# A change to a kernel

A Trainium2 kernel in raw Bass. Each change is traced through the code before it is run; then its result is given, and at the end why.

## The inputs

From the reference program:

~~~python
D_MODEL = 1024
BATCH = 1
SEQ = 512
DEPTH = 2
CHUNK = 64
MEM_LEN = 256
N_A_LAYERS = DEPTH // 2
N_B_LAYERS = DEPTH - N_A_LAYERS
MEM_HEADS = 4
MEM_HEAD_DIM = 64
MEM_W = MEM_HEADS * MEM_HEAD_DIM
MAIN_W = D_MODEL - MEM_W
CONV_W = MAIN_W
CONV_K = 3
DIFF_HEAD_DIM = 64
DIFF_HEADS = MAIN_W // (2 * DIFF_HEAD_DIM)
DIFF_QK = DIFF_HEADS * DIFF_HEAD_DIM
ROPE_DIM = DIFF_HEAD_DIM // 4
ROPE_THETA = 500000.0
D_FF = 4 * D_MODEL
Q_BLOCK = 128
EPS = 1e-6
SUBLN_EPS = 1e-5
DEPTH_2 = 1
D_MIX = D_MODEL
CONV_CH = D_MIX // 2
CONV_GROUPS = 8
CONV_WIDTH = 31
SB_HEADS = 8
SB_HEAD_DIM = 64
SB_WIDTH = SB_HEADS * SB_HEAD_DIM
D_FF_2 = int(math.ceil((8 * D_MODEL / 3) / 256) * 256)
IN_COLS = 2 * CONV_CH + 3 * SB_WIDTH
_drawn_inputs = setup_inputs
def setup_inputs(seed=0):
    out = dict(first_inputs(seed))
    for name, value in second_inputs(seed + 1).items():
        if name != "x":
            out[name + "_2"] = value
    return out
def setup_inputs(seed=0):
    import zlib
    import numpy as np
    out = dict(_drawn_inputs(seed))
    spreads = {}
    factors = {'norm_mlp': 3.811,
     'b_q_norm': 8.0,
     'b_subln': 45.368,
     'kv_norm': 5.144,
     'k_norm': 8.0,
     'mem_norm': 8.0,
     'mem_q_norm': 8.0,
     'mem_k_norm': 8.0,
     'conv_b_2': 22.424,
     'conv_ln_g_2': 117.511,
     'conv_ln_b_2': 200.0,
     'g_pre_mix_2': 8.0,
     'attn_norm_g_2': 64.0,
     'g_post_mix_2': 31.494,
     'g_pre_ffn_2': 24.734,
     'g_post_ffn_2': 34.996}
    for name, (base, spread) in spreads.items():
        noise = np.random.default_rng([zlib.crc32(name.encode()), seed]).standard_normal(out[name].shape)
        drawn = base * np.exp(spread * noise) if base else spread * noise
        out[name] = __import__('jax').numpy.asarray(drawn.astype(out[name].dtype))
    for name, factor in factors.items():
        out[name] = (out[name] * factor).astype(out[name].dtype)
    return out
~~~

## The kernel

This version passes the check below. Parts that the changes do not touch are left out, as marked.

~~~python
import itertools
import math
import numpy as np
import concourse.bass as bass
from concourse import mybir
ALU = mybir.AluOpType
ACT = mybir.ActivationFunctionType
AX = mybir.AxisListType
F32 = mybir.dt.float32
F32R = mybir.dt.float32r
BF16 = mybir.dt.bfloat16
T = 512
D = 1024
EPS = 1e-6
SUBLN_EPS = 1e-5
LAM_INIT = 0.8 - 0.6 * math.exp(-0.3)
N_RAW = 4
N_SPLIT = 3
# ... lines 19 to 22 left out
    parts, at = [], 0
# ... lines 24 to 53 left out
    one = np.ones((128, 128), np.float32)
# ... lines 55 to 63 left out
    def wait_ge(self, sem, value):
        if value > self.met.get(sem.name, 0):
            self.e.wait_ge(sem, value)
            self.met[sem.name] = value
class Chunk:
    def __init__(self, first, ks, n, tiles, at):
        self.first, self.ks, self.n, self.tiles, self.at = first, ks, n, tiles, at
        self.kts = [len(k) for k in ks]
        self.last = first + len(ks) - 1
def build(nc, cols, ins, out):
    sems = {}
    def S(name):
        if name not in sems:
            sems[name] = nc.alloc_semaphore(f"s_{name}")
        return sems[name]
# ... lines 79 to 91 left out
    banks = [nc.alloc_psum_tensor(f"ps{b}", [128, 512], F32) for b in range(8)]
    X = sb([128, 4, D])
# ... lines 94 to 97 left out
    WH = [sb([128, 1024], F32R) for _ in range(N_SPLIT)]
    WL = [sb([128, 1024], F32R) for _ in range(N_SPLIT)]
    CON = sb([128, 2 * 128 + 64])
# ... lines 101 to 103 left out
    MQ, MK = sb([128, 128], BF16), sb([128, 128], BF16)
# ... lines 105 to 113 left out
    ONES = CON[:, 128:256]
# ... lines 115 to 117 left out
        at = [r_off if off is None else off]
# ... lines 119 to 123 left out
        take.at = at
# ... lines 125 to 130 left out
    SL, CH = {}, {}
    n_at = [0]
    def slab(parts, r0, kt, gain=None):
        src, at = [], 0
# ... lines 135 to 139 left out
    def chunk(parts, ks, tiles=4, gain=None):
        first = len(slabs)
# ... lines 142 to 146 left out
    def by(per, rows=8):
# ... lines 148 to 254 left out
    def quarter(l, g, b, a):
        return S(f"db{b}_{a}"), 16 * (4 * l + g + 1)
    def raw_of(i):
        if i in QSLAB:
            l, g, j, a = QSLAB[i]
            _, _, _, _, b, k = order(l, g)[j]
# ... lines 261 to 280 left out
    def sums(job, n=4):
# ... lines 282 to 286 left out
    def attention_steps(slots, u0, every, after=0):
# ... lines 288 to 295 left out
    PLAN_A = [[] for _ in range(38)]
# ... lines 297 to 304 left out
    for i in range(2):
        PLAN_A[9 + 3 * i] += [("qt", 2 + i)]
        PLAN_A[28 + i] += [("na", "k", 1, i)]
        PLAN_A[30 + i] += [("nb", "k", 1, i)]
        PLAN_A[32 + i] += [("kt", 1, i)]
    HEADS = (4, 5, 0, 1, 2, 3)
# ... lines 311 to 316 stand in the diff
        PLAN_B[4 + t].append(("turn", t, 1))
    for c, buf, at in (("qb", "QB", 13), ("kb", "KB", 29), ("qa", "QA", 45), ("ka", "KA", 61)):
        for t in range(4):
            PLAN_B[at + t].append(("ev", c, t))
            PLAN_B[at + t + 2].append(("na", buf, t))
            PLAN_B[at + t + 4].append(("nb", buf, t))
    for t in range(4):
        PLAN_B[16 + t].append(("qt", t))
        PLAN_B[24 + 3 * t].append(("rt", "QB", t))
        PLAN_B[37 + t].append(("rt", "KB", t))
        PLAN_B[52 + t].append(("rt", "QA", t))
        PLAN_B[71 + t + (t > 0)].append(("rt", "KA", t))
# ... lines 329 to 337 left out
    for s in range(30):
# ... lines 339 to 343 left out
        if s < 24:
            PLAN_B[p].append(("D", s))
        if 0 <= s - 2 < 24:
            PLAN_B[p].append(("T", s - 2))
        if 0 <= s - 1 < 24:
            PLAN_B[p].append(("M", s - 1))
        if s < 24:
            PLAN_B[p + 1].append(("X", s))
# ... lines 352 to 497 left out
    for j in range(4):
        PLAN_C += [("v2", j), ("w", CH["v2"].first + min(j, 2) + 3)]
# ... lines 500 to 561 left out
    def numbered(m, plan, heads0):
        m.plan = plan
        m.bank6, m.hi, m.one, m.head, m.rope, m.key = {}, {}, {}, {}, {}, {}
        splits = 0
        for step in [s for slot in plan for s in slot]:
            kind, key = step[0], step[1:]
            if kind in ("kt", "qt", "t", "o", "rt", "T", "N"):
                m.bank6[step] = len(m.bank6)
                m.hi[step], m.one[step] = splits, len(m.bank6) - 1 - splits
                splits += kind != "N"
            if kind == "na":
                m.head[key] = heads0 + len(m.head)
            if (kind == "na" and key[0] in ("QB", "QA")) or (kind == "nb" and key[0] in ("KB", "KA")):
                m.rope[key] = len(m.rope)
# ... lines 576 to 581 stand in the diff
    B.l, B.pre, B.name, B.lb, B.tb, B.pb = 1, "mb_", "B", 0, 2, 3
    B_NORMS = [("B",) + s[1:] if s[0] == "na" else ("sub", s[1]) for slot in PLAN_B for s in slot if s[0] in ("na", "sums")]
    assert B_NORMS == [("B",) + s[1:] if s[0] == "nb" else ("sub", s[1]) for slot in PLAN_B for s in slot
                       if s[0] in ("nb", "R")]
    USE = {n: i for i, n in enumerate(
        ["mem", "mix0"] + [("A",) + k for k in A.head] + ["mlp0", "mix1"] + B_NORMS
        + ["mlp1", "pre_mix"] + PAIR_NORMS + [("post", 0, t) for t in range(4)] + ["pre_ffn"]
        + [("post", 1, t) for t in range(4)])}
    A.quad, A.after = {}, {}
    for i, a in enumerate(A.head):
        A.quad[a] = i % 2
        A.after[a] = USE[("A",) + list(A.head)[i - 2]] + 1 if i >= 2 else 0
# ... lines 594 to 599 left out
    KMh, KMl, VMh, VMl = zip(*[[top_take([128, 2, 256], F32R) for _ in range(4)] for _ in range(2)])
# ... lines 601 to 617 left out
    DB = {b: [take([128, 1024]) for _ in range(2)] for b in ("11", "12", "21", "22", "T2")}
    assert take.at[0] <= r_end1 + 8192
    AR = [(Bh[:, 2 * z:2 * z + 2, :].rearrange("p a (b c) -> p (a b) c", b=2),
# ... lines 621 to 628 left out
    def a_ready(l, g, j):
        _, name, n = a_of(l, g, j)
# ... lines 631 to 652 left out
    QA = take([128, 4, 512])
    KB = place([128, 4, 256], F32, s2_off)
    KA = place([128, 4, 512], F32, s1_off)
    B.QMh, B.QMl = take([128, 2, T], F32R), take([128, 2, T], F32R)
    E1, E2 = take([128, 3, 512]), take([128, 2, 512])
    PTs = [(take([128, 2, 256], F32R), take([128, 2, 256], F32R)), (take([128, 4, 256], F32R), take([128, 4, 256], F32R))]
    OS, OQ1, OT = take([128, 512]), take([128, 512]), take([128, 512])
# ... lines 660 to 666 left out
    B.MX = take([128, 4, 8])
    assert take.at[0] <= r_end1 + 8192, (take.at[0], r_end1, r_off)
    B.EX = place([128, 2, 512], F32, b_off)
    B.PH, B.PL = place([128, 512], F32R, b_off + 4096), place([128, 512], F32R, b_off + 6144)
    B.OM = place([128, 2, 256], F32, b_off + 8192)
    QT = {"QA": (place([128, 4, T], F32R, b_off), place([128, 4, T], F32R, b_off + 8192)),
          "QB": (place([128, 2, T], F32R, b_off + 16384), place([128, 2, T], F32R, b_off + 20480))}
    KT = {"KA": (place([128, 4, T], F32R, b_off + 16384), place([128, 4, T], F32R, b_off + 24576)),
          "KB": (place([128, 2, T], F32R, b_off + 24576), place([128, 2, T], F32R, b_off + 28672))}
    VAh, VAl = place([128, 4, 512], F32R, a_off), place([128, 4, 512], F32R, a_off + 16384)
    CC = [(place([128, T], F32R, a_off + at), place([128, T], F32R, a_off + at + 2048))
# ... lines 678 to 681 left out
    B.cc = lambda i: (B.QMh[:, :, 128 * i:128 * i + 128], B.QMl[:, :, 128 * i:128 * i + 128])
    ROWS = {"QB": QB, "KB": KB, "QA": QA, "KA": KA}
    WIDE = {"QB": 8, "KB": 4, "QA": 8, "KA": 8}
    B.q = lambda i: QB[:, i, 256:512]
    B.q_dst = lambda i: (B.QMh[:, :, 128 * i:128 * i + 128], B.QMl[:, :, 128 * i:128 * i + 128])
    NLAM, SUBG = LAM[:, 261:262], LAM[:, 262:263]
    def heads_of(g):
        h = HEADS[g]
        return ("B", h - 4, 2) if h >= 4 else ("A", h, 4)
    def values_of(g, kb):
        x, h, _ = heads_of(g)
        hi, lo = (VBh, VBl) if x == "B" else (VAh, VAl)
        return hi[:, kb, 128 * h:128 * h + 128], lo[:, kb, 128 * h:128 * h + 128]
    RN = HST[:, 48:52]
    def unit_scale(u):
        x, h, _ = heads_of(u // 4)
        return RQ["Q" + x][:, u % 4, 2 * h:2 * h + 2]
# ... lines 699 to 743 left out
        kind = step[0]
# ... lines 745 to 757 left out
    def sync_program(e):
# ... lines 759 to 761 left out
        def load_quarter(l, g, b):
# ... lines 763 to 769 left out
            for a in range(2):
# ... lines 771 to 776 left out
                e.dma_start(DBS[l][d][a][:, :].rearrange("p (k c) -> p k c", k=2), src).then_inc(S(f"db{b}_{a}"), 16)
# ... lines 778 to 791 left out
        for i in IN_RING:
            parts, kt, n, _, _ = slabs[i]
            r = RING[i]
            if r == N_RAW:
                for t in range(4):
                    e.dma_start(X[:, t, :], ins["x"][0, 128 * t:128 * t + 128, :]).then_inc(S(f"x{t}"), 16)
# ... lines 798 to 804 left out
        for t in range(4):
            q.wait_ge(S("post_dve"), 8 + 2 * t + 1)
            e.dma_start(out[0, 128 * t:128 * t + 128, 0:512], X[:, t, 0:512]).then_inc(S("stored"), 16)
        q.wait_ge(S("stored"), 16 * 8)
    def gpsimd_program(e):
# ... lines 810 to 846 left out
        for slot in B.plan:
            for s in slot:
                if s[0] in ("na", "nb") and s[1:] in B.rope and (s[0] == "na") == (s[1][0] == "Q"):
                    rope(*s[1:])
                elif s[0] == "C":
                    g = s[1]
                    hi, lo = CC[HEADS[g]]
                    q.wait_ge(S("sub_hi"), g + 1)
                    TTT(lo[:, :], OT[:, :], hi[:, :].bitcast(F32), ALU.subtract).then_inc(S("sub_lo"), 1)
# ... lines 856 to 858 left out
        e.dma_start(GP[:, :], ins["g_post_mix_2"].broadcast_to([128, D])).then_inc(S("gp"), 16)
        q.wait_ge(S("post_v"), 8)
        e.dma_start(GP[:, :], ins["g_post_ffn_2"].broadcast_to([128, D])).then_inc(S("gp"), 16)
    def tensor_program(e):
        q = Lane(e)
        mm = e.matmul
        at = {"slab": 0}
# ... lines 866 to 870 left out
        def mm3(ps, lh, ll, rh, rl, start, stop, skip=False):
            k = dict(skip_group_check=True) if skip else {}
            mm(ps, lh, rh, start=start, stop=False, **k)
            mm(ps, lh, rl, start=False, stop=False, **k)
            return mm(ps, ll, rh, start=False, stop=stop, **k)
        def no_step(*a):
            pass
        def tile_t(xh, xl, job, bank, free, turn=no_step, step=no_step):
# ... lines 879 to 923 left out
        def turn_first(src, job, tiles=4):
# ... lines 925 to 927 left out
        def turn_next(src, job, k, tiles=4):
# ... lines 929 to 937 left out
        def mem_step(m, kind, *a):
            p, step = m.pre, (kind,) + a
            turns = banks[m.tb]
            if step in m.bank6:
                q.wait_ge(S(p + "b6_lo"), m.hi[step])
# ... lines 943 to 957 left out
            elif kind == "s":
                u, i, pr = a[0], a[0] // 2, a[0] % 2
                q.wait_ge(S(p + "b6_lo"), m.hi["qt", i] + 1)
                if m.l == 0:
                    q.wait_ge(S(p + "b6_lo"), m.hi["kt", 0, pr] + 1)
                else:
                    q.wait_ge(S("ma_b6_lo"), A.hi["kt", 1, pr] + 1)
# ... lines 965 to 976 left out
            elif kind == "v":
                u, pr = a[0], a[0] % 2
                q.wait_ge(S(p + "b6_lo"), m.hi["t", u] + 1)
# ... lines 980 to 1021 left out
        def gates_ready(k):
            if k < 6:
                q.wait_ge(S("gate_lo"), k + 1)
            else:
                q.wait_ge(S("ma_b6_lo"), A.hi["o", 3] + 1)
# ... lines 1027 to 1031 left out
        def product(l, g, j, behind=None):
            _, b, out, first, _, _ = order(l, g)[j]
# ... lines 1034 to 1047 left out
            def part(a, t, w):
                _, wh, wl = w
                for r in range(2):
                    k, x, w = 2 * a + r, slice(128 * t, 128 * t + 128), slice(512 * r, 512 * r + 512)
                    m = mm3(banks[b + t][:, :], ah[:, k, x], al[:, k, x], wh[:, w], wl[:, w], first and k == 0, k == 3,
# ... lines 1053 to 1075 left out
        def mlp(l, behind=None):
# ... lines 1077 to 1079 left out
            turn_first(X, job)
# ... lines 1081 to 1085 left out
            for step in PLAN_M[l]:
                if step[0] == "U":
                    g, m = step[1:]
                    tile_t(Ah, Al, job, u_bank(g, m), lambda: free(g, m),
                           turn_in_tile(X, job) if (g, m) == (0, 0) else no_step)
                elif step[0] == "spread":
                    q.wait_ge(S("turn_lo"), 8 * JOB[job] + 8)
                    spread(X, job)
                elif step[0] == "P":
                    product(l, *step[1:], behind if step[1:] == (3, 6) else None)
        def row_turn(t, half):
# ... lines 1097 to 1099 left out
            for k in range(4):
                i = e.transpose(banks[t][:, 128 * k:128 * k + 128], X[:, t, 512 * half + 128 * k:512 * half + 128 * k + 128],
# ... lines 1102 to 1111 left out
        def piece(c, j, t, ks):
# ... lines 1113 to 1115 left out
            _, wh, wl = in_use[c, j]
            b = t if c == ("o2", 1) else 4 + t
            out = isinstance(c, tuple)
            for k in ks:
                a = slice(128 * t, 128 * t + 128)
# ... lines 1121 to 1123 left out
                else:
                    if k < 6:
                        q.wait_ge(S("sub_lo"), HEADS.index(k) + 1)
                    else:
                        q.wait_ge(S("mb_b6_lo"), B.hi["o", 3] + 1)
                    xh, xl = CC[k][0][:, a], CC[k][1][:, a]
                first, last = k == chunk.ks[0][0], k == chunk.ks[-1][-1]
                if first:
                    piece_free(c, t)
                w = slice(512 * chunk.ks[j].index(k), 512 * chunk.ks[j].index(k) + 512)
                m = mm3(banks[b][:, :], xh, xl, wh[:, w], wl[:, w], first, last)
# ... lines 1135 to 1139 left out
        def piece_free(c, t):
# ... lines 1141 to 1153 left out
                q.wait_ge(S("res"), RES["o1", 0] + t + 1)
            elif c == ("o2", 0):
                q.wait_ge(S("res"), RES["o1", 1] + t + 1)
            elif c == ("o2", 1):
                q.wait_ge(*((S("rs_v"), USE["sub", 5] + 1), (S("df_exp"), 48), (S("sub_d"), 6), (S("sub_os"), 6))[t])
# ... lines 1159 to 1167 stand in the diff
                q.wait_ge(S("mb_b6_lo"), B.hi[step])
                q.wait_ge(S("sub_d"), B.one[step])
            if kind == "turn":
                row_turn(*a)
            elif kind == "rt":
                buf, t = a
                q.wait_ge(S("roped"), 2 * B.rope[buf, t] + 2)
                n = 2 if buf in ("QB", "KB") else 4
# ... lines 1176 to 1202 stand in the diff
                for j in range(i + 1):
                    m = e.transpose(banks[B.tb][:, 128 * j:128 * j + 128], E1[:, u % 3, 128 * j:128 * j + 128], IDENT)
                m.then_inc(S("mb_b6"), 1)
            elif kind == "V":
                g, w = a
                q.wait_ge(S("mb_b6_lo"), B.hi["T", 4 * g + 2 * w + 1] + 1)
# ... lines 1209 to 1212 left out
                for kb in range(2 * w + 2):
                    vh, vl = values_of(g, kb)
                    m = mm3(banks[B.pb][:, 256 * w:256 * w + 256], vh, vl, ph[:, kb, :], pl[:, kb, :], kb == 0,
                            kb == 2 * w + 1)
                m.then_inc(S("df_v"), 1)
            elif kind == "sums" and a[0] >= 4:
                q.wait_ge(S("df_exp"), 48)
                q.wait_ge(S("rs_v"), USE["sub", a[0] - 1] + 1)
                head_sums(a[0]).then_inc(S("df_s"), 1)
            elif kind == "N":
                g = a[0]
                q.wait_ge(S("rs_n"), 3 * USE["sub", g] + 3)
# ... lines 1225 to 1227 left out
        for p, slot in enumerate(B.plan):
            if p == 1:
                row_turn(3, 0)
            if p < len(PIECES):
                c, j, t = PIECES[p]
                piece(c, j, t, CH[c].ks[j])
            if p == len(PIECES):
# ... lines 1235 to 1250 left out
        turn_first(X, "pre_mix")
# ... lines 1252 to 1256 left out
        def v2_slab(j):
            c = CH["v2"]
            _, wh, wl = next_slab()
            for t in range(4):
                if j == 0:
                    q.wait_ge(S("spread"), 4)
                a = slice(128 * t, 128 * t + 128)
                for r, k in enumerate(c.ks[j]):
                    w = slice(512 * r, 512 * r + 512)
                    m = mm3(banks[4 + t][:, :], Ah[:, k, a], Al[:, k, a], wh[:, w], wl[:, w], k == 0, k == 7)
# ... lines 1267 to 1276 left out
        def logits(u):
            z, p = u % 2, u // 2 % 3
            r = slice(64 * z, 64 * z + 64)
# ... lines 1280 to 1285 left out
            for c in range(4):
                mm3(zap(z, c), KZh[r, p, 128 * c:128 * c + 128], KZl[r, p, 128 * c:128 * c + 128],
                    QZh[r, p, QS0[c]:T], QZl[r, p, QS0[c]:T], c != 3, False, skip=True)
                m = 256 if c == 3 else 128
                i = mm(zap(z, c)[:, 0:m], IDB[:, :], STB[:, 256 - m:256], start=False, stop=False,
# ... lines 1291 to 1293 left out
        def between(u):
            z = u % 2
            for half, part in enumerate((SPh, SPl)):
# ... lines 1297 to 1300 left out
                for b in (3, 2, 1, 0):
                    for c in range(b, 4):
                        lhs = NTRI if c == b else NONE_
                        i = mm(zap(z, b)[:, QS0[c] - QS0[b]:], lhs[:, :], part[:, OFF[c]:OFF[c] + T - QS0[c]],
                               start=False, stop=(c == 3 and half == 1), skip_group_check=True)
            i.then_inc(S("between"), 1)
        def values(u):
# ... lines 1308 to 1313 left out
            for c in range(4):
                i = mm3(banks[6][:, QS0[c]:T], VZh[:, c, 128 * p:128 * p + 128], VZl[:, c, 128 * p:128 * p + 128],
                        ATh[:, OFF[c]:OFF[c] + T - QS0[c]], ATl[:, OFF[c]:OFF[c] + T - QS0[c]], c == 0, c == 3)
            i.then_inc(S("values"), 1)
        def conv_group(g):
            taps = CV_GROUPS[g]
            q.wait_ge(S("cv_g"), 1)
            for k in taps:
                q.wait_ge(S("diag"), 8 if g == 2 else 6 if k >= 16 else 2 * g + 2)
                x = slice(k, k + T)
                m = mm3(banks[7][:, :], DH[:, k % 16, :], DL[:, k % 16, :], GLH[:, x], GLL[:, x], k == taps[0],
                        k == taps[-1])
            m.then_inc(S("cv_used"), 1)
        def block_step(kind, *a):
# ... lines 1328 to 1330 left out
            if kind == "tile":
                n = IN_FIRST.index(a[0]) if a[0] in IN_FIRST else -1
                tile_t(Ah, Al, "pre_mix", n % 4 if n >= 0 else 7, lambda: in_free(n) if n >= 0 else None,
                       turn_in_tile(X, "pre_mix") if n == 0 else no_step)
                if n == 0:
                    q.wait_ge(S("turn_lo"), 8 * JOB["pre_mix"] + 8)
                    spread(X, "pre_mix")
# ... lines 1338 to 1362 left out
            elif kind == "ln_sub":
                q.wait_ge(S("ln_s"), 3)
                mm(banks[7][:, :], ONES, T4[:, 0, :], start=True, stop=True).then_inc(S("ln_ps"), 1)
# ... lines 1366 to 1380 left out
        def strip(w, ks, t, b, xh, xl, ready, first, last, skip=False):
            _, wh, wl = w
# ... lines 1383 to 1457 left out
    def scalar_program(e):
        q = Lane(e)
        act = e.activation
        at = {"hi": 0}
# ... lines 1462 to 1464 left out
        def weights(to, half=0):
            while at["hi"] < 2 * min(to, NSLAB) + half:
                i, h = at["hi"] // 2, at["hi"] % 2
                parts = 2 if i in IN_ONE else 1
                _, kt, n, gain, k0 = slabs[i]
                a = slice(h * kt * n // 2, (h + parts) * kt * n // 2)
                raw, ready = raw_of(i)
                q.wait_ge(*ready)
                q.wait_ge(S("w_used"), i - N_SPLIT + 1)
                g = col(gain, k0 + h) if gain else 1.0
                act(WH[i % N_SPLIT][:, a], raw[:, a], ACT.Copy, scale=g).then_inc(S("w_hi"), parts)
                at["hi"] += parts
# ... lines 1477 to 1480 left out
        def rsqrt(use, n):
# ... lines 1482 to 1486 left out
            act(g, r, ACT.Exp, scale=-0.5).then_inc(S("rs_e"), 1)
        def turn(job, dst, gain, k, tiles=4):
            q.wait_ge(S("turn_ps"), 8 * JOB[job] + k + 1)
            q.wait_ge(S("col"), 16)
            act(dst[:, k, 0:128 * tiles], banks[4 + k % 4][:, 0:128 * tiles], ACT.Copy, scale=col(gain, k)).then_inc(
# ... lines 1492 to 1495 left out
        def mem_step(m, kind, *a):
# ... lines 1497 to 1509 left out
            elif kind in ("kt", "qt", "t", "o"):
                q.wait_ge(S(p + "b6"), m.bank6[step] + 1)
                if kind == "kt":
                    l, pr = a
                    act(KMh[l][:, pr, :], turns[:, 0:256], ACT.Copy, scale=col(f"memk{l}")).then_inc(S(p + "b6_hi"), 1)
                elif kind == "qt":
                    act(m.q_dst(a[0])[0], turns[:, 0:256].rearrange("p (a b) -> p a b", a=2), ACT.Copy,
                        scale=col(f"memq{m.l}")).then_inc(S(p + "b6_hi"), 1)
# ... lines 1518 to 1523 left out
            elif kind == "x":
                u, i, pr = a[0], a[0] // 2, a[0] % 2
                M = m.MX[:, u % 4, :]
# ... lines 1527 to 1529 left out
                for hh in range(2):
                    sc = 0.125 if m.l == 0 else RQ["QB"][:, i, 4 + 2 * pr + hh:5 + 2 * pr + hh]
                    act(m.EX[:, u % 2, 256 * hh:256 * hh + 256], banks[m.lb + hh][:, 0:256], ACT.Exp,
                        bias=M[:, 2 + hh:3 + hh], scale=sc, accum_out=M[:, 4 + hh:5 + hh]).then_inc(S(p + "exp"), 1)
# ... lines 1534 to 1544 left out
        def mem_out(l):
            for t in range(2):
# ... lines 1547 to 1549 left out
                act(KS[:, l, t, :], banks[2 * l + t][:, 0:256], ACT.Copy, scale=r).then_inc(S("ks"), 1)
                act(VMh[l][:, t, :], banks[2 * l + t][:, 256:512], ACT.Copy, scale=r).then_inc(S("mem_v_hi"), 1)
# ... lines 1552 to 1567 left out
        weights(c.first + 4)
        for t in range(4):
            q.wait_ge(*tile_of(c, t))
            q.wait_ge(S("rs_n"), 3 * USE["mix0"] + 3)
            act(QS[:, t, :], banks[t][:, 0:256], ACT.Copy, scale=rms("mix0", t, 1)).then_inc(S("qs"), 1)
# ... lines 1573 to 1590 left out
        for n in range(2):
            for j in range(4):
                weights(CH["wo", 0, n].first + j + 3)
        def mlp(l):
            job = f"mlp{l}"
            for t in range(2):
                square(X, job, t)
            for k in range(4):
                turn(job, Ah, job, k)
            for t in range(2, 4):
                square(X, job, t)
# ... lines 1602 to 1628 left out
        def unit_step(kind, *a):
            step = (kind,) + a
            if kind in ("rt", "T"):
                q.wait_ge(S("mb_b6"), B.bank6[step] + 1)
            if kind == "turn":
                row_turn(4 * a[1] + a[0])
                square(X, "mix1", a[0])
                if a[0] == 3:
                    rsqrt("mix1", 4)
            elif kind == "ev":
# ... lines 1639 to 1642 left out
                if c == "va":
                    q.wait_ge(S("w_used"), CH["va"].first + 2)
                    act(VAh[:, t, :], banks[4 + t][:, :], ACT.Copy, scale=r).then_inc(S("v_hi"), 1)
                    return
                buf = c.upper()
                if buf == "QA":
                    q.wait_ge(S("mb_b6"), B.bank6["rt", "KB", 3] + 1)
                elif buf == "KA":
                    q.wait_ge(S("mb_b6"), B.bank6["rt", "QB", 3] + 1)
                if buf == "QB":
                    act(QB[:, t, 256:512], banks[4 + t][:, 256:512], ACT.Copy, scale=r).then_inc(S("rows_m"), 1)
                h = 2 if buf in ("QB", "KB") else 4
                act(ROWS[buf][:, t, 0:128 * h].rearrange("p (h w d) -> p w h d", w=2, h=h),
                    banks[4 + t][:, 0:128 * h].rearrange("p (w h d) -> p w h d", w=2, h=h), ACT.Copy, scale=r).then_inc(
                    S("rows"), 1)
                if buf == "KB":
                    act(VBh[:, t, :], banks[4 + t][:, 256:512], ACT.Copy, scale=r).then_inc(S("v_hi"), 1)
                if buf == "QB" and t == 0:
                    q.wait_ge(S("lam_s"), 4)
                    act(LAM[:, 258:260], LAM[:, 256:258], ACT.Exp).then_inc(S("lam_e"), 1)
# ... lines 1663 to 1673 left out
            elif kind == "rt":
                buf, t = a
                n = WIDE[buf] // 2
                d = slice(128 * t, 128 * t + 128)
# ... lines 1678 to 1682 left out
                elif buf == "KA":
                    q.wait_ge(S("df_s"), 8)
                hi = (QT if buf[0] == "Q" else KT)[buf][0]
                act(hi[:, :, d], banks[B.tb][:, 0:128 * n].rearrange("p (a b) -> p a b", a=n), ACT.Copy,
                    scale=col("qg" if buf[0] == "Q" else "kg")).then_inc(S("mb_b6_hi"), 1)
# ... lines 1688 to 1696 left out
            elif kind == "M":
                u = a[0]
                q.wait_ge(S("df_r"), 2 * u + 2)
                E = E2[:, u % 2, 0:128 * (u % 4 + 1)]
                act(E, E, ACT.Copy, scale=B.MX[:, u % 4, 7:8]).then_inc(S("df_g"), 1)
            elif kind == "X":
                u, i = a[0], a[0] % 4
                nk = 128 * (i + 1)
                M = B.MX[:, u % 4, :]
                q.wait_ge(S("df_max"), 3 * u + 3)
                if u >= 3:
                    q.wait_ge(S("mb_b6"), B.bank6["T", u - 3] + 1)
# ... lines 1709 to 1715 stand in the diff
                q.wait_ge(S("df_v"), 2 * g + 2)
                q.wait_ge(S("sub_d"), g)
                act(OS[:, :], banks[B.pb][:, :], ACT.Copy).then_inc(S("sub_os"), 1)
                q.wait_ge(S("sub_os"), g + 1)
                q.wait_ge(S("rs_v"), USE["sub", g - 1] + 1 if g else 0)
                act(OQ1[:, :], OS[:, :], ACT.Square).then_inc(S("sub_sq"), 1)
            elif kind == "R":
                rsqrt(("sub",) + a, 4)
            elif kind == "C":
                g = a[0]
                q.wait_ge(S("sub_d"), g + 1)
                if g == 0:
                    q.wait_ge(S("mb_b6"), B.bank6["rt", "KA", 3] + 1)
# ... lines 1729 to 1731 left out
        weights(CH["qb"].first + 2)
        row_turn(3)
        for p, slot in enumerate(B.plan):
            if p < len(PIECES) and PIECES[p][2] % 2 == 1:
                c, j, t = PIECES[p]
                weights(CH[c].first + j + 2, t // 2 + 1)
# ... lines 1738 to 1744 left out
        for t in range(2):
            square(X, "pre_mix", t)
        for k in range(4):
            turn("pre_mix", Ah, "pre_mix", k)
        for t in range(2, 4):
            square(X, "pre_mix", t)
# ... lines 1751 to 1754 left out
        act(CWH[:, :], COL[:, cols["convw"] + 3:cols["convw"] + 124:4], ACT.Copy).then_inc(S("cw"), 1)
        def block_step(kind, *a):
# ... lines 1757 to 1776 left out
            elif kind == "v2_out":
                for t in range(4):
                    q.wait_ge(*tile_of(CH["v2"], t))
                    act(VZh[:, t, :], banks[4 + t][:, :], ACT.Copy, scale=rms("pre_mix", t, 1)).then_inc(S("vz_hi"), 1)
            elif kind == "lg":
# ... lines 1782 to 1788 left out
                act(LN_[:, :], LN_[:, :], ACT.Exp, scale=-1.0).then_inc(S("sb_e"), 1)
                q.wait_ge(S("sb_e"), u + 1)
                act(LN_[:, :], LN_[:, :], ACT.Ln, bias=1.0).then_inc(S("sb_l"), 1)
# ... lines 1792 to 1796 left out
            elif kind == "ex":
                u = a[0]
                q.wait_ge(S("at_lo"), u)
                for b in range(3):
                    q.wait_ge(S("between"), u + 1)
                    act(TT[:, ZOF[b]:ZOF[b] + ZN[b]], banks[3 * (u % 2) + b][:, 0:ZN[b]], ACT.Exp).then_inc(
# ... lines 1803 to 1808 left out
            elif kind == "kp":
                u = a[0]
                r = slice(64 * (u % 2), 64 * (u % 2) + 64)
# ... lines 1812 to 1818 left out
            elif kind == "co" and a[0] == 0:
                q.wait_ge(S("cv_used"), 1)
                act(CV[:, 3, :], banks[7][:, :], ACT.Identity, bias=col("convb", 3)).then_inc(S("cv_ev"), 1)
# ... lines 1822 to 1835 left out
            elif kind == "silu":
                j = a[0]
                q.wait_ge(S("ln_dve"), j + 5)
                act(CV[:, j, :], CV[:, j, :], ACT.Silu, bias=col("lnb", j), scale=col("lng", j)).then_inc(S("ln_act"), 1)
# ... lines 1840 to 1895 left out
        for t in range(4):
            q.wait_ge(S("post_dve"), 8 + 2 * t + 2)
            e.dma_start(out[0, 128 * t:128 * t + 128, 512:1024], X[:, t, 512:1024]).then_inc(S("stored"), 16)
    def vector_program(e):
# ... lines 1900 to 1903 left out
        at = {"lo": 0}
        def weights(to, half=0):
            while at["lo"] < 2 * min(to, NSLAB) + half:
                i, h = at["lo"] // 2, at["lo"] % 2
                parts = 2 if i in IN_ONE else 1
                _, kt, n, gain, k0 = slabs[i]
                a = slice(h * kt * n // 2, (h + parts) * kt * n // 2)
                q.wait_ge(S("w_hi"), 2 * i + h + parts)
                lo, raw, hi = WL[i % N_SPLIT][:, a], raw_of(i)[0][:, a], WH[i % N_SPLIT][:, a].bitcast(F32)
                if gain:
                    stt(lo, raw, col(gain, k0 + h), hi, ALU.mult, ALU.subtract).then_inc(S("w_lo"), 1)
                else:
                    tt(lo, raw, hi, ALU.subtract).then_inc(S("w_lo"), parts)
                at["lo"] += parts
        def rsqrt_a(use, src, n, scale, eps):
            u = USE[use]
            q.wait_ge(S("rs_n"), 3 * (u - 4) + 3)
            ts(SM[:, u % 4, 0:n], src, scale, eps, ALU.mult, ALU.add).then_inc(S("rs_v"), 1)
# ... lines 1922 to 1934 left out
        def turn(job, hi, lo, gain, k, tiles=4):
# ... lines 1936 to 1939 left out
        def mem_step(m, kind, *a):
            p, step = m.pre, (kind,) + a
            turns = banks[m.tb]
            if kind in ("na", "nb"):
# ... lines 1944 to 1946 left out
                if kind == "na":
                    q.wait_ge(S("head_sq"), h + 1)
                    e.tensor_reduce(st[:, 4:8], m.scratch[z], AX.X, ALU.add).then_inc(S("head_sum"), 1)
# ... lines 1950 to 1956 left out
            elif kind in ("kt", "qt", "t", "o"):
                q.wait_ge(S(p + "b6_hi"), m.hi[step] + 1)
# ... lines 1959 to 1972 left out
            elif kind == "s":
                u, i, pr = a[0], a[0] // 2, a[0] % 2
                M = m.MX[:, u % 4, :]
                q.wait_ge(S(p + "out"), u - 3)
                for hh in range(2):
                    q.wait_ge(S(p + "logits"), 2 * u + hh + 1)
                    e.tensor_reduce(M[:, hh:hh + 1], banks[m.lb + hh][:, 0:256], AX.X, ALU.max).then_inc(S(p + "max"), 1)
                q.wait_ge(S(p + "max"), 3 * u + 2)
                if m.l == 0:
                    ts(M[:, 2:4], M[:, 0:2], -0.125, None, ALU.mult).then_inc(S(p + "max"), 1)
                else:
                    q.wait_ge(S("rs_n"), 3 * USE["B", "QB", i] + 3)
                    stt(M[:, 2:4], M[:, 0:2], -1.0, RQ["QB"][:, i, 4 + 2 * pr:6 + 2 * pr], ALU.mult, ALU.mult).then_inc(
                        S(p + "max"), 1)
            elif kind == "x":
                u = a[0]
                M = m.MX[:, u % 4, :]
                q.wait_ge(S(p + "exp"), 2 * u + 2)
                e.reciprocal(M[:, 6:8], M[:, 4:6]).then_inc(S(p + "recip"), 1)
            elif kind == "v":
                u, i, pr = a[0], a[0] // 2, a[0] % 2
                M = m.MX[:, u % 4, :]
# ... lines 1995 to 1998 left out
                tt(m.OM[:, i % 2, 128 * pr:128 * pr + 128].rearrange("p (h d) -> p h d", h=2),
                   banks[m.pb][:, 128 * pr:128 * pr + 128].rearrange("p (h d) -> p h d", h=2),
                   M[:, 6:8].unsqueeze(2).broadcast_to([128, 2, 64]), ALU.mult).then_inc(S(p + "out"), 1)
# ... lines 2002 to 2021 left out
        e.memset(MQ[:, :], 0.0).then_inc(S("bits"), 1)
        e.memset(MK[:, 0:64], 0.0).then_inc(S("bits"), 1)
        e.memset(MK[:, 64:128], NEG).then_inc(S("bits"), 1)
# ... lines 2025 to 2029 left out
        for h in range(2):
            e.memset(MQ[64 * h:64 * h + 1, 0:64], 1.0).then_inc(S("bits"), 1)
# ... lines 2032 to 2132 left out
        def a_lo(l, g, j):
            q.wait_ge(S("h_hi"), h_done(l, g, j))
            hi, lo = AR[(7 * g + j) % 4]
            tt(lo, a_of(l, g, j)[0], hi.bitcast(F32), ALU.subtract).then_inc(S("h_lo"), 1)
        def mlp(l, behind=None):
# ... lines 2138 to 2145 left out
            def add(t, n, y):
                nonlocal count
                x = X[:, t, 512 * n:512 * n + 512]
# ... lines 2149 to 2202 left out
        def row_turn(n):
            t, half = n % 4, n // 4
            q.wait_ge(S("turn_hi"), 8 * JOB["mix1"] + n + 1)
            a, d = slice(4 * half, 4 * half + 4), slice(128 * t, 128 * t + 128)
# ... lines 2207 to 2215 left out
        weights(CH["qb"].first + 2)
        row_turn(3)
        q.wait_ge(S("lam_in"), 48)
        for k in range(2):
            a = slice(128 * k, 128 * k + 64)
            tt(LAM[:, a], LAM[:, a], LAM[:, 128 * k + 64:128 * k + 128], ALU.mult).then_inc(S("lam_s"), 1)
            q.wait_ge(S("lam_s"), 2 * k + 1)
            e.tensor_reduce(LAM[:, 256 + k:257 + k], LAM[:, a], AX.X, ALU.add).then_inc(S("lam_s"), 1)
        def unit_step(kind, *a):
            step = (kind,) + a
            if kind in ("rt", "T"):
                q.wait_ge(S("mb_b6_hi"), B.hi[step] + 1)
# ... lines 2228 to 2231 left out
            elif kind == "ev":
                c, t = a
                if c in ("kb", "va"):
                    q.wait_ge(S("v_hi"), (4 if c == "va" else 0) + t + 1)
                    hi, lo, n = (VBh, VBl, 256) if c == "kb" else (VAh, VAl, 512)
                    stt(lo[:, t, :], banks[4 + t][:, 512 - n:512], rms("mix1", t, 1), hi[:, t, :].bitcast(F32), ALU.mult,
# ... lines 2238 to 2244 left out
            elif kind == "na":
# ... lines 2246 to 2250 left out
                e.tensor_reduce(st, HSQB[:, 0:n, :], AX.X, ALU.add).then_inc(S("head_sum"), 1)
                q.wait_ge(S("head_sum"), h + 1)
                m, eps = (1.0, 64 * EPS) if buf[0] == "Q" else (1.0 / 64, EPS)
                rsqrt_a(("B",) + a, st, n, m, eps)
            elif kind == "nb":
                buf, t = a
                n = WIDE[buf]
                if buf[0] == "Q":
# ... lines 2259 to 2266 left out
            elif kind == "rt":
                buf, t = a
                n = 2 if buf == "QB" else WIDE[buf] // 2
                d = slice(128 * t, 128 * t + 128)
                hi, lo = (QT if buf[0] == "Q" else KT)[buf]
                stt(lo[:, :, d], banks[B.tb][:, 0:128 * n].rearrange("p (a b) -> p a b", a=n),
                    col("qg" if buf[0] == "Q" else "kg"), hi[:, :, d].bitcast(F32), ALU.mult, ALU.subtract).then_inc(
                    S("mb_b6_lo"), 1)
            elif kind == "D":
# ... lines 2276 to 2286 stand in the diff
                stt(M[:, 2:4], M[:, 0:2], -1.0, unit_scale(u), ALU.mult, ALU.mult).then_inc(S("df_max"), 1)
            elif kind == "X":
                u = a[0]
                M = B.MX[:, u % 4, :]
                q.wait_ge(S("df_exp"), 2 * u + 2)
                e.reciprocal(M[:, 6:8], M[:, 4:6]).then_inc(S("df_r"), 1)
                q.wait_ge(S("df_r"), 2 * u + 1)
                q.wait_ge(S("lam_d"), 3)
                ts(M[:, 7:8], M[:, 7:8], NLAM, None, ALU.mult).then_inc(S("df_r"), 1)
            elif kind == "M":
                u = a[0]
                E = E1[:, u % 3, 0:128 * (u % 4 + 1)]
                q.wait_ge(S("df_g"), u + 1)
                stt(E, E, B.MX[:, u % 4, 6:7], E2[:, u % 2, 0:128 * (u % 4 + 1)], ALU.mult, ALU.add).then_inc(S("df_c"), 1)
            elif kind == "T":
                u, i = a[0], a[0] % 4
                c = slice(128 * (i % 2), 128 * (i % 2) + 128)
                hi, lo = PTs[i // 2]
# ... lines 2305 to 2312 stand in the diff
            elif kind == "N":
                g = a[0]
                q.wait_ge(S("mb_b6"), B.bank6[step] + 1)
                q.wait_ge(S("sub_os"), g + 1)
                q.wait_ge(S("sub_hi"), g)
                q.wait_ge(S("sub_lo"), g)
# ... lines 2319 to 2322 left out
        def add_out(c, t):
            x = X[:, t, 512 * c[1]:512 * c[1] + 512]
            n = RES[c] + t
            q.wait_ge(*tile_of(CH[c], t))
            q.wait_ge(S("res"), {("o1", 0): 0, ("o1", 1): 0, ("o2", 0): RES["o1", 0] + t + 1,
                                 ("o2", 1): RES["o1", 1] + t + 1}[c])
            tt(x, banks[t if c == ("o2", 1) else 4 + t][:, :], x, ALU.add).then_inc(S("res"), 1)
        for c, ps in ((1, PTs[0]), (3, PTs[1])):
# ... lines 2331 to 2337 stand in the diff
                if s[0] in ("qt", "s", "x", "t", "v", "o"):
# ... lines 2339 to 2344 stand in the diff
                add_out(c, t)
        mlp(1, no_step)
        for k in range(4):
            turn("pre_mix", Ah, Al, "pre_mix", k)
        weights(SL["in", "g0"] + 2)
        for k in range(4, 8):
# ... lines 2351 to 2355 left out
        tt(CWL[:, :], COL[:, cols["convw"] + 3:cols["convw"] + 124:4], CWH[:, :].bitcast(F32), ALU.subtract).then_inc(
# ... lines 2357 to 2392 left out
        def diagonals(g):
            taps = CV_GROUPS[g]
            for part in ([k for k in taps if k < 16], [k for k in taps if k >= 16]):
# ... lines 2396 to 2403 left out
                at = slice(part[0], part[-1] + 1)
# ... lines 2405 to 2407 left out
        def block_step(kind, *a):
# ... lines 2409 to 2419 left out
            elif kind == "lo" and a[0] in QK:
                x = a[0]
                i, p = QK.index(x), int(x[1]) % 3
                hi, lo = (QZh, QZl) if x[0] == "q" else (KZh, KZl)
                q.wait_ge(S("qk_hi"), i + 1)
                tt(lo[:, p, :], QKS[:, i % 2, :], hi[:, p, :].bitcast(F32), ALU.subtract).then_inc(S("qk_lo"), 1)
# ... lines 2426 to 2430 left out
            elif kind == "sp":
                u = a[0]
                q.wait_ge(S("sb_l"), u + 1)
                for b in range(3):
                    o = slice(ZOF[b], ZOF[b] + ZN[b])
# ... lines 2436 to 2448 left out
            elif kind == "ps":
                q.wait_ge(S("pair_ps"), a[0] + 1)
                rsqrt_a(("pair",) + a, banks[6][:, 0:8], 8, 1.0 / 64, EPS)
# ... lines 2452 to 2483 left out
            elif kind == "ln_var":
                q.wait_ge(S("ln_ps"), 2)
                rsqrt_a(("ln",), banks[7][:, 0:8:2], 4, 1.0 / 512, EPS)
# ... lines 2487 to 2514 left out
        def post_add(c, t, h):
            o = slice(512 * h, 512 * h + 512)
            q.wait_ge(S("post_v"), 8 * c + 2 * t + h + 1)
            stt(X[:, t, o], TF[:, t, o], FS[:, 8 + t:9 + t], X[:, t, o], ALU.mult, ALU.add).then_inc(S("post_dve"), 1)
# ... lines 2519 to 2630 left out
~~~

## The check

Each version is built for the chip and then run in the instruction-level simulator with its race detector on. The run must end, and the outputs must be finite and agree with the reference within bounds. A version can fail by a data race, a semaphore race, a deadlock, NaN or inf, wrong values, a read of memory that it has not written, or a refusal by the build. The simulator fills memory that was never written with NaN and refuses most reads of bytes that still belong to an earlier tile.

## Change 1, to the kernel above

~~~diff
--- before.py
+++ after.py
@@ -311,6 +311,7 @@
     PIECES = [(c, j, t) for c in ("qb", "kb", "qa", "ka", "va", ("o1", 0), ("o1", 1), ("o2", 0))
               for j in range(1 if c == ("o2", 0) else len(CH[c].ks)) for t in range(4)]
     PLAN_B = [[] for _ in range(len(PIECES) + 8)]
+    KEY_ROWS = 69
     def unit_at(s):
         return 44 + 3 * s if s < 8 else 74 + (s - 8) * 3 // 2 if s < 24 else 97 + (s - 24) * 3 // 2
     for t in range(4):
@@ -576,6 +577,9 @@
             if kind == "nb" and key[0] in ("KB", "KA"):
                 m.key[key] = heads0 + len(m.key)
         return m
+    def logit_columns(i):
+        at = 128 if i == 1 else 0
+        return slice(at, at + 128 * (i + 1))
     A = numbered(Mem(), PLAN_A, 0)
     B = numbered(Mem(), PLAN_B, len(A.head))
     A.l, A.pre, A.name, A.lb, A.tb, A.pb = 0, "ma_", "A", 4, 6, 7
@@ -1159,9 +1163,24 @@
         def head_sums(g):
             q.wait_ge(S("sub_sq"), g + 1)
             for t in range(4):
-                m = mm(banks[B.lb][:, 256 + 2 * t:258 + 2 * t], OQ1[:, 128 * t:128 * t + 128], ONES[:, 0:2], start=True,
+                m = mm(banks[B.lb][:, 384 + 2 * t:386 + 2 * t], OQ1[:, 128 * t:128 * t + 128], ONES[:, 0:2], start=True,
                        stop=True)
             return m
+        def unit_logits(u):
+            i = u % 4
+            x, h, _ = heads_of(u // 4)
+            nk, cols = 128 * (i + 1), logit_columns(i)
+            (Qh, Ql), (Kh, Kl) = QT["Q" + x], KT["K" + x]
+            q.wait_ge(S("mb_b6_lo"), B.hi["rt", "K" + x, i] + 1)
+            q.wait_ge(S("mb_b6_lo"), B.hi["rt", "Q" + x, i] + 1)
+            for w in range(2):
+                r = slice(64 * w, 64 * w + 64)
+                mm3(banks[B.lb + w][:, cols], Qh[r, h, 128 * i:128 * i + 128], Ql[r, h, 128 * i:128 * i + 128],
+                    Kh[r, h, 0:nk], Kl[r, h, 0:nk], True, False)
+            for w in range(2):
+                r = slice(64 * w, 64 * w + 64)
+                m = mm(banks[B.lb + w][:, cols.stop - 128:cols.stop], MQ[r, :], MK[r, :], start=False, stop=True)
+            m.then_inc(S("df_s"), 1)
         def unit_step(kind, *a):
             step = (kind,) + a
             if step in B.bank6:
@@ -1176,27 +1195,17 @@
                 for h in range(n):
                     m = e.transpose(banks[B.tb][:, 128 * h:128 * h + 128], ROWS[buf][:, t, 128 * h:128 * h + 128], IDENT)
                 m.then_inc(S("mb_b6"), 1)
-            elif kind == "D":
+            elif kind == "D" and a[0] % 4 != 1:
                 u, i = a[0], a[0] % 4
-                x, h, _ = heads_of(u // 4)
-                nk = 128 * (i + 1)
-                (Qh, Ql), (Kh, Kl) = QT["Q" + x], KT["K" + x]
-                q.wait_ge(S("mb_b6_lo"), B.hi["rt", "K" + x, i] + 1)
-                q.wait_ge(S("mb_b6_lo"), B.hi["rt", "Q" + x, i] + 1)
                 q.wait_ge(S("mb_exp"), 16)
                 q.wait_ge(S("df_exp"), 2 * u)
                 if i == 0 and u >= 8:
                     head_sums(u // 4 - 2)
-                if i == 1 and u >= 8:
+                if i == 2 and u >= 8:
                     q.wait_ge(S("rs_v"), USE["sub", u // 4 - 2] + 1)
-                for w in range(2):
-                    r = slice(64 * w, 64 * w + 64)
-                    mm3(banks[B.lb + w][:, 0:nk], Qh[r, h, 128 * i:128 * i + 128], Ql[r, h, 128 * i:128 * i + 128],
-                        Kh[r, h, 0:nk], Kl[r, h, 0:nk], True, False)
-                for w in range(2):
-                    r = slice(64 * w, 64 * w + 64)
-                    m = mm(banks[B.lb + w][:, nk - 128:nk], MQ[r, :], MK[r, :], start=False, stop=True)
-                m.then_inc(S("df_s"), 1)
+                unit_logits(u)
+                if i == 0:
+                    unit_logits(u + 1)
             elif kind == "T":
                 u, i = a[0], a[0] % 4
                 q.wait_ge(S("df_c"), u + 1)
@@ -1709,7 +1718,7 @@
                 q.wait_ge(S("df_c"), u - 1)
                 r = unit_scale(u)
                 for w, E in ((0, E1[:, u % 3, 0:nk]), (1, E2[:, u % 2, 0:nk])):
-                    act(E, banks[B.lb + w][:, 0:nk], ACT.Exp, bias=M[:, 2 + w:3 + w], scale=r[:, w:w + 1],
+                    act(E, banks[B.lb + w][:, logit_columns(i)], ACT.Exp, bias=M[:, 2 + w:3 + w], scale=r[:, w:w + 1],
                         accum_out=M[:, 4 + w:5 + w]).then_inc(S("df_exp"), 1)
             elif kind == "O":
                 g = a[0]
@@ -2276,11 +2285,11 @@
                 u, i = a[0], a[0] % 4
                 nk = 128 * (i + 1)
                 M = B.MX[:, u % 4, :]
-                q.wait_ge(S("df_s"), u + 1)
+                q.wait_ge(S("df_s"), u + (2 if i == 0 else 1))
                 q.wait_ge(S("df_c"), u - 3)
                 q.wait_ge(S("df_g"), u - 3)
                 for w in range(2):
-                    e.tensor_reduce(M[:, w:w + 1], banks[B.lb + w][:, 0:nk], AX.X, ALU.max).then_inc(S("df_max"), 1)
+                    e.tensor_reduce(M[:, w:w + 1], banks[B.lb + w][:, logit_columns(i)], AX.X, ALU.max).then_inc(S("df_max"), 1)
                 x, _, _ = heads_of(u // 4)
                 q.wait_ge(S("rs_n"), 3 * USE["B", "Q" + x, i] + 3)
                 q.wait_ge(S("df_max"), 3 * u + 2)
@@ -2305,8 +2314,8 @@
                 tt(lo[:, 0:i + 1, c], banks[B.tb][:, 0:128 * (i + 1)].rearrange("p (c q) -> p c q", c=i + 1),
                    hi[:, 0:i + 1, c].bitcast(F32), ALU.subtract).then_inc(S("mb_b6_lo"), 1)
             elif kind == "sums":
-                q.wait_ge(S("df_s"), 4 * a[0] + 9 if a[0] < 4 else 21 + a[0])
-                rsqrt_a(("sub",) + a, banks[B.lb][:, 256:264:2], 4, 1.0 / 128, SUBLN_EPS)
+                q.wait_ge(S("df_s"), 4 * a[0] + 10 if a[0] < 4 else 21 + a[0])
+                rsqrt_a(("sub",) + a, banks[B.lb][:, 384:392:2], 4, 1.0 / 128, SUBLN_EPS)
             elif kind == "R":
                 q.wait_ge(S("mb_b6"), B.bank6["N", a[0] - 1] + 1 if a[0] else 0)
                 rsqrt_b(("sub",) + a, RN, 4)
@@ -2331,7 +2340,9 @@
             for x in ps:
                 e.memset(x[:, c, 0:128].bitcast(F32), 0.0).then_inc(S("df_pad"), 1)
         for p, slot in enumerate(B.plan):
-            if p < len(PIECES) and PIECES[p][2] % 2 == 1:
+            rows_first = KEY_ROWS <= p < KEY_ROWS + 7
+            split = p < len(PIECES) and PIECES[p][2] % 2 == 1
+            if split and not rows_first:
                 c, j, t = PIECES[p]
                 weights(CH[c].first + j + 2, t // 2 + 1)
             for s in slot:
@@ -2339,6 +2350,9 @@
                     mem_step(B, *s)
                 else:
                     unit_step(*s)
+            if split and rows_first and p > KEY_ROWS:
+                c, j, t = PIECES[p]
+                weights(CH[c].first + j + 2, t // 2 + 1)
         weights(CH["o2", 1].last + 3)
         for c in (("o2", 0), ("o2", 1)):
             for t in range(4):
~~~

### Trace

1. Hunks in order.
 - `KEY_ROWS = 69` names a slot.
 - `logit_columns(i)` gives 0:128, 128:384, 0:384, 0:512 for i = 0..3.
 - `head_sums` moves from columns 256:264 to 384:392 of bank `B.lb` = 0.
 - `unit_logits(u)` holds the logit and mask matmuls into banks 0 and 1 and the `df_s` increment.
 - Tensor "D" skips i = 1, issues u and u+1 together at i = 0, and moves the `rs_v` wait from i = 1 to i = 2.
 - The scalar exp and vector max read `logit_columns(i)`; the vector "D" at i = 0 waits for `df_s` u+2.
 - "sums" waits 4g+10 instead of 4g+9 and reads 384:392:2.
 - The vector `weights` calls in slots 69..75 go behind the slot's steps, and the one at 69 is dropped.

2. Names and shapes. `logit_columns` and `KEY_ROWS` sit in `build`, before the engine programs that close over them. The local `cols` in `unit_logits` hides the argument of `build` only inside that function. For i = 1 the slice is 256 wide, and `Kl[r, h, 0:nk]` and `E1[:, u % 3, 0:nk]` also have 256. Mask columns `cols.stop - 128:cols.stop` are 0:128, 256:384, 256:384 and 384:512, the diagonal block each time. All stay inside 512 fp32, one bank.

3. Written bits. Does unit u+1's `start=True` damage unit u's finished logits in the same bank? PSUM in the Trainium skill says first_mm clears bits over bank × quadrants and leaves data. Unit u's last matmul (`stop=True`) precedes unit u+1's first on the in-order matmul stream, so no open group loses its bits. Unit u+1's own mask matmul follows its own start in that bank. The sums likewise survive as data.

4. Waits lost with the skipped "D" at i = 1: `mb_exp` 16, `df_exp` 2(u+1), `rs_v`.
 - The first already stands at i = 0.
 - The second guarded unit u's logits from being overwritten; 0:128 and 128:384 are now disjoint.
 - Columns 128:384 last held unit u-1 (i = 3, 0:512). Its exps are covered by `q.wait_ge(S("df_exp"), 2 * u)`, and those exps waited `df_max` 3(u-1)+3, so the vector reads are done too.

 For u = 8 that is `df_exp` 16; for u = 20 it is 40.

5. Does PE write bank 0 or 1 for unit u+1 while another engine reads the bank for unit u? The vector "D" at i = 0 waits `u + (2 if i == 0 else 1)`: u = 0 needs 2, u = 8 needs 10, u = 20 needs 22, reached only when both sets are written. The scalar exp of u waits `df_max` 3u+3, which follows that. The next writer, u+2, waits `df_exp` 2u+4, behind both exps. PE and the readers stay apart.

6. Can the vector max of u+1 read bank 0 while ScalarE exponentiates u there? The skill counts read against read as a collision. "X" of u goes into slot p+1. Taking p as `unit_at(s)` (its assignment is left out), "D" of u+1 is at 47 against "X" at 45 for u = 0. For u = 8, `unit_at(8)` = 74 and `unit_at(9)` = 75, so both fall in slot 75. The loop appends "X" of 8 in trip 8 and "D" of 9 in trip 9, so "X" stands first. The vector "X" has `q.wait_ge(S("df_exp"), 2 * u + 2)`, so the max of u+1 is behind both exps of u.

7. Head sums, g = 0: PE in "D" of u = 8 waits `df_exp` 16, then `sub_sq` 1, writes 384:392, then units 8 and 9, leaving `df_s` = 10. The vector "sums" waits 4·0+10 = 10, so it cannot meet unit 9's writes in the bank. Unit 10 (i = 2) waits `rs_v` for that sum before writing, and unit 11 writes 384:512 only later. At g = 3: u = 20, count 22, wait 22. For g = 4 and 5 the waits 25 and 26 match 24 units plus one increment each, and the vector reads the moved columns. With 4g+9 kept, PE could have been writing unit 4g+9 during the read; the new number prevents that. Its place against ScalarE's exp depends on left-out plan lines; the change does not move that step.

8. Does u+1 ask PE for a transposed row not yet issued? u = 0, slot 44: rows 1 of "QB" and "KB" are at 27 and 38. u = 8, slot 74: "QA" 1 at 53, "KA" 1 at 71+1+1 = 73, one slot before. "KA" 2 is also at 74, appended before "D", and is not needed by unit 9. Evacuation of "KA" 1 needs `df_s` 8, given by unit 7 at slot 65. No cycle. The "KA" overwrite of the "QB" and "KB" operands is still guarded, since `df_s` 8 means units 0..7 have been read.

9. Vector plan order: could the later `rs_v` wait block? It used to stand before unit 4g+9, so "sums" is ahead of the vector "D" of 4g+9, and hence of 4g+10. Its `df_s` count comes from the same PE step that runs the head sums. No block follows.

10. Dropped `weights` at 69. Plan spacing gives 16 pieces per chunk, so slots 68..71 are "va" j = 1. The call would convert the first half of slab `CH["va"].first + 3`. `weights` is a while loop over `at["lo"]`, so slot 71's call (half 2) converts both halves. PE needs that slab at slot 76. Slots 73 and 75 convert slab first+4, needed at 80.

11. Could the later conversion stall its own inputs? ScalarE still makes the high parts in slots 69 and 71; slab first+4 at 73 waits `w_used` first+2, met by PE's piece at 71, whose slab was converted by slot 63. Vector steps 69..75 need rows, `df_s` 10 and exps, none of which needs slabs first+3 or first+4. Raw-buffer refills are left out, but N_RAW = 4 and the delay is at most two slots. `w_lo` is still raised in slab order by one engine.

12. Weighing. No fault was reached. The riskiest access is unit u+1's early write into banks 0 and 1 beside unit u's unread logits. It is closed by disjoint columns and by `q.wait_ge(S("df_s"), u + (2 if i == 0 else 1))`, with 4g+10 doing the same for the sums. What remains open lies in left-out plan lines. The forecast is a pass.

Verdict before the run: it passes the check (chance of passing: 89 in 100).

### Result

The version passed the check. It also gave the right result on a Trainium2 chip.

## Why change 1 passed

A near version failed with a data race:

~~~text
PsumBankConflict: PSUM bank conflict (core 0): PE WRITE(ps0) and the earlier PE WRITE(ps0) both use PSUM bank 0, partitions 0-31, and nothing orders them: the earlier instruction is PE instruction #3044 and engine PE is only synchronized with PE instructions through #3012. PSUM collision: two Tensor Engine matmuls from different row tiles (stationary operands at SBUF partitions 0 and 64, tiling mode 64x128) write the same PSUM bank quadrant (partitions 0-127 and 0-127) without ordering. The PE array runs different row tiles of one tiling mode concurrently; on trn2 this is NRT error 1004 (PSUM_COLLISION) at 4 or more fp32 columns per matmul and silently wrong sums at 1-2 columns.
[cut]
~~~

From that version to this one (the hunks that bear on the fault; 3 others are left out):

~~~diff
--- before.py
+++ after.py
@@ -578,9 +578,7 @@
                 m.key[key] = heads0 + len(m.key)
         return m
-    def logits_of(i, w):
-        if i < 2:
-            nk = 128 * (i + 1)
-            return banks[B.lb + i][:, nk * w:nk * w + nk]
-        return banks[B.lb + w][:, 0:128 * (i + 1)]
+    def logit_columns(i):
+        at = 128 if i == 1 else 0
+        return slice(at, at + 128 * (i + 1))
     A = numbered(Mem(), PLAN_A, 0)
     B = numbered(Mem(), PLAN_B, len(A.head))
@@ -1166,7 +1164,22 @@
             q.wait_ge(S("sub_sq"), g + 1)
             for t in range(4):
-                m = mm(banks[B.lb][:, 256 + 2 * t:258 + 2 * t], OQ1[:, 128 * t:128 * t + 128], ONES[:, 0:2], start=True,
+                m = mm(banks[B.lb][:, 384 + 2 * t:386 + 2 * t], OQ1[:, 128 * t:128 * t + 128], ONES[:, 0:2], start=True,
                        stop=True)
             return m
+        def unit_logits(u):
+            i = u % 4
+            x, h, _ = heads_of(u // 4)
+            nk, cols = 128 * (i + 1), logit_columns(i)
+            (Qh, Ql), (Kh, Kl) = QT["Q" + x], KT["K" + x]
+            q.wait_ge(S("mb_b6_lo"), B.hi["rt", "K" + x, i] + 1)
+            q.wait_ge(S("mb_b6_lo"), B.hi["rt", "Q" + x, i] + 1)
+            for w in range(2):
+                r = slice(64 * w, 64 * w + 64)
+                mm3(banks[B.lb + w][:, cols], Qh[r, h, 128 * i:128 * i + 128], Ql[r, h, 128 * i:128 * i + 128],
+                    Kh[r, h, 0:nk], Kl[r, h, 0:nk], True, False)
+            for w in range(2):
+                r = slice(64 * w, 64 * w + 64)
+                m = mm(banks[B.lb + w][:, cols.stop - 128:cols.stop], MQ[r, :], MK[r, :], start=False, stop=True)
+            m.then_inc(S("df_s"), 1)
         def unit_step(kind, *a):
             step = (kind,) + a
@@ -1183,24 +1196,15 @@
                     m = e.transpose(banks[B.tb][:, 128 * h:128 * h + 128], ROWS[buf][:, t, 128 * h:128 * h + 128], IDENT)
                 m.then_inc(S("mb_b6"), 1)
-            elif kind == "D":
+            elif kind == "D" and a[0] % 4 != 1:
                 u, i = a[0], a[0] % 4
-                x, h, _ = heads_of(u // 4)
-                nk = 128 * (i + 1)
-                (Qh, Ql), (Kh, Kl) = QT["Q" + x], KT["K" + x]
-                q.wait_ge(S("mb_b6_lo"), B.hi["rt", "K" + x, i] + 1)
-                q.wait_ge(S("mb_b6_lo"), B.hi["rt", "Q" + x, i] + 1)
                 q.wait_ge(S("mb_exp"), 16)
-                if i != 1:
-                    q.wait_ge(S("df_exp"), 2 * u)
+                q.wait_ge(S("df_exp"), 2 * u)
                 if i == 0 and u >= 8:
                     head_sums(u // 4 - 2)
                 if i == 2 and u >= 8:
                     q.wait_ge(S("rs_v"), USE["sub", u // 4 - 2] + 1)
-                for w in range(2):
-                    r = slice(64 * w, 64 * w + 64)
-                    mm3(logits_of(i, w), Qh[r, h, 128 * i:128 * i + 128], Ql[r, h, 128 * i:128 * i + 128],
-                        Kh[r, h, 0:nk], Kl[r, h, 0:nk], True, False)
-                    m = mm(logits_of(i, w)[:, nk - 128:nk], MQ[r, :], MK[r, :], start=False, stop=True)
-                m.then_inc(S("df_s"), 1)
+                unit_logits(u)
+                if i == 0:
+                    unit_logits(u + 1)
             elif kind == "T":
                 u, i = a[0], a[0] % 4
~~~

The easiest place to break is the pair of row tiles. The two halves of a unit use `r = slice(64 * w, 64 * w + 64)`, so their stationary operands start at SBUF partitions 0 and 64. The PSUM skill page says that different row tiles may not access one PSUM bank at the same time, and that two such writes to one bank × quadrant raise the collision.

`banks[B.lb + w][:, cols]` keeps this right: `w` picks the bank, for the logits and for the mask matmul. Tile 0 writes bank 0 and tile 64 writes bank 1, in both units of the pair. Packing two units into one bank separates them by columns only, and within each bank the same row tile follows itself.

The near version's `logits_of(i, w)` returned `banks[B.lb + i][:, nk * w:nk * w + nk]` for i < 2, so both row tiles shared a bank at disjoint columns. Its message names exactly that: two PE writes to ps0, stationary operands at partitions 0 and 64, unordered. The part shown does not name the source lines; the pair is likely the `w == 0` and `w == 1` matmuls of a unit with i = 0. The kernel before the change also used `banks[B.lb + w]`.

The trace in hindsight. The forecast was right, but the trace never asked about row tiles, the risk that broke the near version. Step 5 tests PE only against the readers, and step 3 tests only written bits, leaning on the in-order matmul stream, which does not separate row tiles in one bank. The printed `banks[B.lb + w]` would have closed it.

Steps 4, 5 and 7 decide the readers' side: `df_exp` 2u, `df_s` u+2 and 4g+10 all recount. 

Step 7 left the sums against ScalarE's exp to left-out lines; step 10 infers chunk spacing, and step 11 leaves raw refills unseen. The pass settles these for the simulator; the chip run gave the right result.

To carry over. When a change repacks matmul outputs in PSUM, list for each bank the start partitions of the stationary operands that write it. Unordered matmuls from different row tiles of one tiling mode need separate banks or quadrants, and disjoint columns do not help.
